# A change to a kernel

A Trainium2 kernel in raw Bass. Each change is traced through the code before it is run; then its result is given, and at the end why.

## The inputs

From the reference program:

~~~python
D_MODEL = 1024
BATCH = 1
SEQ = 128
DEPTH = 1
DEC_BATCH = 1
DEC_SEQ = 256
PAST_LEN = 128
GRID_W = 64
N_HEADS = 16
QK_NOPE_DIM = 64
QK_ROPE_DIM = 32
V_DIM = 64
Q_LORA = 384
KV_LORA = 256
ROPE_BASE = 10000.0
Q_BLOCK = 128
ATTN_SCALE = 1.0 / math.sqrt(QK_NOPE_DIM + QK_ROPE_DIM)
CONV_C = D_MODEL
CONV_K = 31
CONV_PAD = CONV_K // 2
N_EXPERTS = 64
TOP_K = 8
N_GROUPS = 8
TOPK_GROUPS = 4
EXPERT_FF = 256
ROUTED_SCALE = 2.5
EPS = 1e-6
N_MOD = 6
IN_COLS = Q_LORA + KV_LORA + QK_ROPE_DIM + 2 * CONV_C + 2 * D_MODEL
SPLITS = [Q_LORA, Q_LORA + KV_LORA, Q_LORA + KV_LORA + QK_ROPE_DIM,
          Q_LORA + KV_LORA + QK_ROPE_DIM + 2 * CONV_C]
kernel_name = "hybrid_mla_conformer_moe_dit_step"
_drawn_inputs = setup_inputs
def setup_inputs(seed: int = 0) -> dict:
    key = jax.random.key(seed)
    ks = iter(jax.random.split(key, 40))
    def nrm(shape, scale=1.0):
        return jax.random.normal(next(ks), shape, jnp.float32) * scale
    def gain(shape):
        return 1.0 + 0.05 * jax.random.normal(next(ks), shape, jnp.float32)
    L, D = DEPTH, D_MODEL
    return {
        'x_prompt': nrm((BATCH, SEQ, D)),
        'x_sample': nrm((DEC_BATCH, DEC_SEQ, D)),
        'cache_ckv': nrm((DEC_BATCH, L, PAST_LEN, KV_LORA)),
        'cache_krope': nrm((DEC_BATCH, L, PAST_LEN, QK_ROPE_DIM)),
        'c': nrm((DEC_BATCH, D)),
        'c_ctx': nrm((D,)),
        'mod_w': nrm((L, D, N_MOD * D), 0.5 * D ** -0.5),
        'mod_b': nrm((L, N_MOD * D), 0.02),
        'norm1_g': gain((L, D)),
        'w_in': nrm((L, D, IN_COLS), D ** -0.5),
        'q_norm_g': gain((L, Q_LORA)),
        'w_uq': nrm((L, Q_LORA, N_HEADS * (QK_NOPE_DIM + QK_ROPE_DIM)), Q_LORA ** -0.5),
        'kv_norm_g': gain((L, KV_LORA)),
        'w_ukv': nrm((L, KV_LORA, N_HEADS * (QK_NOPE_DIM + V_DIM)), KV_LORA ** -0.5),
        'w_o_attn': nrm((L, N_HEADS * V_DIM, D), (N_HEADS * V_DIM) ** -0.5),
        'conv_w': nrm((L, CONV_K, CONV_C), CONV_K ** -0.5),
        'conv_b': nrm((L, CONV_C), 0.02),
        'conv_ln_g': gain((L, CONV_C)),
        'conv_ln_b': nrm((L, CONV_C), 0.02),
        'w_pw2': nrm((L, CONV_C, D), CONV_C ** -0.5),
        'w_out': nrm((L, D, D), D ** -0.5),
        'norm2_g': gain((L, D)),
        'router_w': nrm((L, D, N_EXPERTS), D ** -0.5),
        'router_bias': nrm((L, N_EXPERTS), 0.01),
        'exp_w_gate': nrm((L, N_EXPERTS, D, EXPERT_FF), D ** -0.5),
        'exp_w_up': nrm((L, N_EXPERTS, D, EXPERT_FF), D ** -0.5),
        'exp_w_down': nrm((L, N_EXPERTS, EXPERT_FF, D), EXPERT_FF ** -0.5),
        'sh_w_gate': nrm((L, D, EXPERT_FF), D ** -0.5),
        'sh_w_up': nrm((L, D, EXPERT_FF), D ** -0.5),
        'sh_w_down': nrm((L, EXPERT_FF, D), EXPERT_FF ** -0.5),
        'final_g': gain((D,)),
    }
def setup_inputs(seed=0):
    import zlib
    import numpy as np
    out = dict(_drawn_inputs(seed))
    spreads = {}
    factors = {'cache_ckv': 3.012,
     'cache_krope': 4.772,
     'q_norm_g': 8.0,
     'conv_b': 4.098,
     'conv_ln_g': 2.872,
     'conv_ln_b': 4.268}
    for name, (base, spread) in spreads.items():
        noise = np.random.default_rng([zlib.crc32(name.encode()), seed]).standard_normal(out[name].shape)
        drawn = base * np.exp(spread * noise) if base else spread * noise
        out[name] = __import__('jax').numpy.asarray(drawn.astype(out[name].dtype))
    for name, factor in factors.items():
        out[name] = (out[name] * factor).astype(out[name].dtype)
    return out
~~~

## The kernel

This version passes the check below. Parts that the changes do not touch are left out, as marked.

~~~python
from contextlib import ExitStack
import concourse.bass as bass
from concourse import mybir
F32 = mybir.dt.float32
F32R = mybir.dt.float32r
I32 = mybir.dt.int32
ALU = mybir.AluOpType
ACT = mybir.ActivationFunctionType
AX = mybir.AxisListType.X
P = 128
D = 1024
KD = D // P
NT = 3
# ... lines 14 to 16 left out
H, ND, VD = 16, 64, 64
HD = ND + RD
SCALE = float(HD) ** -0.5
LATW = QL + KVL + RD
CK = 31
PAD = CK // 2
CW = 400
ZW = CW + CK - 1
NE, FF, TOPK, NG = 64, 256, 8, 8
EPS = 1e-6
# ... lines 27 to 29 left out
IW = 2048
NRAW, NHL = 4, 3
UNROLL = 8
NO_TOKEN = 4096
def constants():
# ... lines 35 to 38 left out
    pick = np.zeros((P, 2))
    pick[[2, 3, 4], 0] = 1
    pick[[0, 1, 4], 1] = 1
# ... lines 42 to 50 left out
    at, n = {}, 0
    for k, v in parts.items():
        at[k] = (n, n + v.shape[1])
        n += v.shape[1]
    return np.concatenate([np.asarray(v, np.float32) for v in parts.values()], axis=1), at
def front_items():
    it = [("mod", b, h) for b in range(4) for h in range(2)]
    it += [("lat", b, h) for b in range(2) for h in range(2)]
# ... lines 59 to 61 left out
    it += [("uk",), ("uv",)]
    it += [("mod", b, h) for b in range(4, 12) for h in range(2)]
    it += [("wo", j) for j in range(4)]
    it += [("pw2", j) for j in range(4)]
    it += [("wout", b, h) for b in range(2) for h in range(2)]
# ... lines 67 to 75 stand in the diff
        if j == 1:
            g += [("qnT", c) for c in range(3)] + [("ckT", c) for c in range(2)]
    g += [("gl", j) for j in range(16)]
    g += [("uq", b, t) for b in range(3) for t in range(NT)]
    g += [("krT",)]
# ... lines 81 to 83 left out
    for h in range(H + 3):
# ... lines 85 to 88 left out
        if h < H and h % 2 == 0:
            g += [("mod", 4 + h // 2)]
# ... lines 91 to 108 left out
def hybrid_step(nc, x_prompt, x_sample, cache_ckv, cache_krope, c, c_ctx, mod_w, mod_b, norm1_g, w_in,
                q_norm_g, w_uq, kv_norm_g, w_ukv, w_o_attn, conv_w, conv_b, conv_ln_g, conv_ln_b, w_pw2,
                w_out, norm2_g, router_w, router_bias, exp_w_gate, exp_w_up, exp_w_down,
                sh_w_gate, sh_w_up, sh_w_down, final_g, consts, at,
                y_prompt, y_sample, new_ckv, new_krope):
    items = front_items()
    item_no = {n: i for i, n in enumerate(items)}
    NI = len(items)
# ... lines 117 to 119 left out
    with ExitStack() as ctx:
        base = 16512
        def sb(name, shape, off_kb, dt=F32):
            return nc.alloc_sbuf_tensor_at(name, shape, dt, offset=base + int(off_kb * 1024))
        def sem(name):
            return ctx.enter_context(nc.semaphore(name))
        def dram(name, shape):
# ... lines 127 to 132 stand in the diff
        CN = consts.shape[1]
        con = sb("con", [P, CN], A)
        vt = sb("vt", [P, 64], A + 3.625)
        cwt = sb("cwt", [P, KD * CK], A + 3.875)
        stat = sb("stat", [P, 64], A + 5)
# ... lines 138 to 146 left out
        x = sb("x", [P, NT, D], A + 8)
# ... lines 148 to 152 left out
        lat = sb("lat", [P, NT + 1, LATW], A + 65)
# ... lines 154 to 158 left out
        modr1 = sb("modr1", [5, 4 * 512], A + 109)
        xn = sb("xn", [P, NT, D], A + 97)
        junk = sb("junk", [P, D], A + 117)
        vrow = sb("vrow", [P, P], A + 121)
        cwrow = sb("cwrow", [CK, D], A + 121.5)
# ... lines 164 to 235 left out
        fgr = sb("fgr", [P, D], A + 105)
        tjunk = sb("tjunk", [P, 512], A + 109)
        tout = [sb(f"tout{i}", [P, D], A + 113 + 4 * i) for i in range(2)]
        sig_d = dram("sig_d", [16, P, T])
        h2_d = dram("h2_d", [T, D])
        x1_d = dram("x1_d", [P, NT, D])
        g2_d = dram("g2_d", [P, 2, D])
        y_d = dram("y_d", [T * TOPK, D])
        sh_d = dram("sh_d", [P, NT, D])
# ... lines 245 to 250 left out
        def cst_of(name, rows=P):
            a, b = at[name]
            return con[0:rows, a:b]
        ident, before, ones, iota = (cst_of(n) for n in ("ident", "before", "ones", "iota"))
        cosv = cst_of("cos").rearrange("p (t a f) -> p t a f", t=2, a=2)
        sinv = cst_of("sin").rearrange("p (t a f) -> p t a f", t=2, a=2)
# ... lines 257 to 266 stand in the diff
        seq = {"a": 0, "v": 0, "p": 0}
        vt_done, cst_done = sem("vt_done"), sem("cst_done")
        ssq_done, rms_v, rms_a, rstd_done, xn_done = (sem(n) for n in ("ssq_done", "rms_v", "rms_a", "rstd_done", "xn_done"))
        ab1_done, pos_done, var_step, pv_half = sem("ab1_done"), sem("pos_done"), sem("var_step"), sem("pv_half")
        f_done, fhi_done, flo_done = sem("f_done"), sem("fhi_done"), sem("flo_done")
# ... lines 272 to 280 left out
        mod_done = sem("mod_done")
# ... lines 282 to 316 left out
        def got(eng, g):
            b, n = use[g]
            eng.wait_ge(filled[b], n + 1)
            return psum[b]
# ... lines 321 to 343 left out
        halves = [n for n in items if n[0] in ("mod", "lat", "wout", "shgu") and n[-1] == 0]
        def wait_used(eng, i):
            n = items[i]
# ... lines 347 to 350 left out
            if kind in ("lat", "uq", "wout"):
                last = (kind, a, 2)
            elif kind in ("gate", "wo", "pw2"):
                last = ({"gate": "gl"}.get(kind, kind), 2 * a + 1)
            else:
                last = {"mod": ("mod", a), "conv": ("cg", a), "uk": ("uk", 7), "uv": ("uv", 3, 1),
                        "router": ("rt", 2), "shgu": ("shgu", 2), "shd": ("shd", 2, 1)}[kind]
            got(eng, last)
        def wait_pt_used(eng, h):
            if h % 2:
                got(eng, ("pv", h // 2))
# ... lines 362 to 369 stand in the diff
            return eng.value_load(rounds_i[0:1, 0:1], min_val=NE // UNROLL - 2, max_val=ROUNDS * NE // UNROLL - 2) + 1
        def in_order(eng, step):
            eng.wait_ge(rtab_done, 1)
            last = rounds_of(eng)
            for k in range(UNROLL):
# ... lines 375 to 385 left out
        def item_shape(n):
            return {"mod": (4, 512), "lat": (4, 336), "conv": (8, 256), "gate": (8, 256), "uq": (3, 512),
                    "uk": (2, 1024), "uv": (2, 1024), "wo": (8, 256), "pw2": (8, 256), "wout": (4, 512),
                    "router": (8, 64), "shgu": (4, 512), "shd": (2, 1024)}[n[0]]
        def cut(tile, n):
            k, w = item_shape(n)
            return tile[:, 0:k * w].rearrange("p (k n) -> p k n", k=k)
        def hl(n):
            i = (item_no[n] - NI) % NHL
            return cut(hi[i], n), cut(lo[i], n)
        def cond_of(t):
            return 0 if t == 0 else 1
# ... lines 398 to 412 stand in the diff
                    _, b, h = n
                    return mod_w[0, 512 * h:512 * h + 512, 512 * b:512 * b + 512]
                if kind == "lat":
                    _, b, h = n
                    return w_in[0, 512 * h:512 * h + 512, 336 * b:336 * b + 336]
                if kind == "gate":
                    return w_in[0, :, LATW + 2048 + 256 * n[1]:LATW + 2048 + 256 * n[1] + 256]
                if kind == "uq":
                    return w_uq[0, :, 512 * n[1]:512 * n[1] + 512]
                if kind in ("wo", "pw2"):
                    return {"wo": w_o_attn, "pw2": w_pw2}[kind][0, :, 256 * n[1]:256 * n[1] + 256]
                if kind == "wout":
                    _, b, h = n
                    return w_out[0, 512 * h:512 * h + 512, 512 * b:512 * b + 512]
# ... lines 427 to 468 stand in the diff
                    sp.wait_ge(sgs_out[1], 16 * 8)
                    sp.wait_ge(pv_out, KD)
                    sp.dma_start(siga[:, :, :], sig_d[0:8].rearrange("j p t -> p j t")).then_inc(siga_in, 16)
                    sp.dma_start(sigc[:, :, :], sig_d[8:16].rearrange("j p t -> p j t")).then_inc(sigc_in, 16)
                if items[i] == ("wout", 0, 1):
# ... lines 474 to 494 left out
            def load_down(i, k):
# ... lines 496 to 499 left out
                sp.dma_start(raw[s][:, :], sv).then_inc(xraw_in[s], 16)
# ... lines 501 to 505 left out
            sp.wait_ge(lo_done, NI - 2)
            load_gate_up(0, 0)
            sp.wait_ge(lo_done, NI - 1)
            load_down(0, 0)
            sp.wait_ge(lo_done, NI)
# ... lines 511 to 540 left out
            for t in range(NT):
                sp.wait_ge(y_done, t + 1)
                dst = y_prompt[0] if t == 0 else y_sample[0, (t - 1) * P:t * P, :]
                sp.dma_start(dst, tout[t % 2][:, :]).then_inc(y_out[t % 2], 16)
# ... lines 545 to 548 left out
        def _(pool):
            pool.memset(zb[:, :, :], 0.0).then_inc(zpad_done, 1)
            pool.wait_ge(latn_done, 2 * NT)
            pool.dma_start(new_ckv[0, 0], lat[:, 0, QL:QL + KVL]).then_inc(cks_out, 16)
            pool.dma_start(new_krope[0, 0], lat[:, 0, QL + KVL:LATW]).then_inc(cks_out, 16)
            pool.wait_ge(krT_done, 1)
            pool.tensor_copy(kT[ND:HD, 1:H, :], kT[ND:HD, 0:1, :].to_broadcast([RD, H - 1, 512])).then_inc(krep_done, 1)
            pool.wait_ge(xn_done, NT)
            pool.dma_start(modr2[4:5, :], mod_b[:, 2048:6144]).then_inc(biasrow2_in, 16)
# ... lines 558 to 594 left out
                gather(0, k)
            in_order(pool, step)
        @block.scalar
        def _(act):
            def split(i):
# ... lines 600 to 610 stand in the diff
            link(act, "a", act.activation(silc[:, :], vt[:, V_C:V_C + 16], ACT.Silu))
            for cc in range(2):
# ... lines 613 to 640 stand in the diff
            for b in range(2):
                split(item_no[("lat", b, 0)] + 2)
                split(item_no[("lat", b, 1)] + 2)
                for t in range(NT):
                    p = got(act, ("lat", b, t))
                    act.activation(lat[:, t, 336 * b:336 * b + 336], p[:, 0:336], ACT.Copy).then_inc(lat_done, 1)
            act.wait_ge(lat_done, 2 * NT)
            for t in range(NT):
                act.activation(junk[:, 0:QL], lat[:, t, 0:QL], ACT.Square, accum_out=stat[:, 16 + t:17 + t]).then_inc(ssq_done, 1)
                act.wait_ge(ssq_done, NT + 2 * t + 1)
                act.activation(junk[:, 0:KVL], lat[:, t, QL:QL + KVL], ACT.Square, accum_out=stat[:, 19 + t:20 + t]).then_inc(ssq_done, 1)
                act.wait_ge(ssq_done, NT + 2 * t + 2)
            act.wait_ge(rms_v, 2)
            act.activation(stat[:, 32:38], stat[:, 24:30], ACT.Sqrt).then_inc(rms_a, 1)
            for j in range(KD):
                split(item_no[("conv", j)] + 2)
# ... lines 657 to 660 left out
                if j == 1:
                    for k in range(3):
                        act.wait_ge(f_done, KD + k + 1)
                        act.activation(qnh[:, k, :], ftmp[:, k % 2, :], ACT.Copy).then_inc(fhi_done, 1)
                    for k in range(2):
                        p = got(act, ("ckT", k))
                        act.activation(ckh[:, k, :], p[:, :], ACT.Copy).then_inc(fhi_done, 1)
# ... lines 668 to 680 left out
            for b in range(3):
                split(item_no[("uq", b)] + 2)
                for t in range(NT):
                    p = got(act, ("uq", b, t))
                    act.activation(qtok[:, t, 512 * b:512 * b + 512], p[:, :], ACT.Copy).then_inc(qtok_done, 1)
# ... lines 686 to 691 left out
            act.activation(kT[ND:HD, 0, :], p[0:RD, :], ACT.Copy).then_inc(krT_done, 1)
            for i in range(8):
                p = got(act, ("uk", i))
                act.activation(kT[0:ND, 2 * i, :], p[0:ND, :], ACT.Copy).then_inc(kT_done, 1)
                act.activation(kT[0:ND, 2 * i + 1, :], p[ND:P, :], ACT.Copy).then_inc(kT_done, 1)
            for h in range(0, H, 2):
                p = got(act, ("qT", h))
                act.activation(qT[:, h, :], p[0:HD, 0:T], ACT.Copy).then_inc(qT_act, 1)
            split(item_no[("uv",)] + 2)
            for kt in range(4):
                for b in range(2):
                    p = got(act, ("uv", kt, b))
                    act.activation(V[:, kt, 512 * b:512 * b + 512], p[:, :], ACT.Copy).then_inc(v_done, 1)
            def exps(h):
                for t in range(NT):
# ... lines 707 to 711 left out
                    act.activation(pr[:, h % 3, a:a + w], p[:, 0:w], ACT.Exp, scale=SCALE,
                                   bias=mx[:, h % 2, t:t + 1],
                                   accum_out=mx[:, h % 2, 4 + t:5 + t]).then_inc(exp_done, 1)
            for h in range(H + 4):
                if h < H:
                    exps(h)
                if h >= 4 and h % 2 == 0:
                    i = (h - 4) // 2
                    p = got(act, ("pv", i))
                    act.activation(aT[:, i, :], p[:, 0:T], ACT.Copy).then_inc(pv_out, 1)
# ... lines 722 to 726 left out
                if 2 <= h < H + 2:
# ... lines 728 to 730 left out
                    act.activation(pT[:, 0:512], p[:, :], ACT.Copy).then_inc(pTv_done, 1)
                    p = got(act, ("pT", h - 2, 1))
                    act.activation(pT[:, 512:896], p[:, 0:384], ACT.Copy).then_inc(pTa_done, 1)
            act.wait_ge(pv_out, KD)
            for k in range(KD):
                act.activation(aTh[:, k, :], aT[:, k, :], ACT.Copy).then_inc(ahi_done, 1)
            split(item_no[("wo", 0)] + 2)
            for k in range(KD):
# ... lines 739 to 741 left out
                act.activation(sq[:, k % 2, :], conv_out(k), ACT.Square).then_inc(sq_done, 1)
            split(item_no[("wo", 1)] + 2)
            act.wait_ge(lnv_done, 1)
            act.activation(sq[:, 1, :], sq[:, 0, :], ACT.Sqrt).then_inc(lns_done, 1)
            for k in range(KD):
# ... lines 747 to 749 left out
                for a, b, o in ((0, P, 0), (P + PAD, P + PAD + 2 * P, P)):
                    act.activation(zf[:, k % 2, o:o + b - a], conv_out(k)[:, a:b], ACT.Silu,
                                   scale=vt[:, V_LG + k:V_LG + k + 1], bias=vt[:, V_LB + k:V_LB + k + 1]).then_inc(zf_done, 1)
                act.wait_ge(zf_done, 2 * k + 2)
                act.activation(swished(k), zf[:, k % 2, :], ACT.Copy).then_inc(znh_done, 1)
            for j in (2, 3):
                split(item_no[("wo", j)] + 2)
            for j in range(4):
                split(item_no[("pw2", j)] + 2)
                for k in (2 * j, 2 * j + 1):
                    act.wait_ge(m_done, KD + k + 1)
                    act.activation(mh[:, k, :], m[:, k, :], ACT.Copy).then_inc(mh_done, 1)
            def rows_of(v, dst):
                for cc in range(2):
                    for b in range(2):
                        p = got(act, ("bc", v, cc, b))
                        act.activation(dst[:, cc, 512 * b:512 * b + 512], p[:, :], ACT.Copy).then_inc(bc_a, 1)
# ... lines 767 to 771 left out
            for t in range(NT):
# ... lines 773 to 775 left out
                act.activation(junk2[:, :], x1[:, t, :], ACT.Square, accum_out=stat[:, 40 + t:41 + t]).then_inc(ssq2_done, 1)
                act.wait_ge(r2v, t + 1)
                act.activation(stat[:, 48 + t:49 + t], stat[:, 44 + t:45 + t], ACT.Sqrt).then_inc(r2a, 1)
            rows_of(5, g2)
            for k in range(KD):
                p = got(act, ("h2T", k))
                act.activation(h2h[:, k, :], p[:, 0:T], ACT.Copy).then_inc(h2h_done, 1)
# ... lines 783 to 788 left out
            for t in range(NT):
                p = got(act, ("shgu", t))
                act.activation(shs[:, t, :], p[:, 0:FF], ACT.Silu).then_inc(shs_done, 1)
            def gate_up_hi(i, k, q):
# ... lines 793 to 796 left out
                src = raw[s][:, :].rearrange("p (w k n) -> p k w n", w=2, k=4)
                dst = hi[s][:, :].rearrange("p (k w n) -> p k w n", w=2, k=4)
                act.activation(dst, src, ACT.Copy).then_inc(ghi_done, 1)
            def down_hi(i, k):
# ... lines 801 to 804 left out
                act.activation(hi[s][:, :], raw[s][:, :], ACT.Copy).then_inc(dhi_done, 1)
            def turn_hi(i, k):
# ... lines 807 to 810 left out
                for b in range(2):
                    act.activation(xgh[k % 2][:, 4 * b:4 * b + 4, :],
                                   psum[2 + b][:, :].rearrange("p (k n) -> p k n", k=4), ACT.Copy).then_inc(xgh_done, 1)
            def gate_act(i, k):
# ... lines 815 to 818 left out
                act.activation(sg[:, :], psum[k % 2][:, 0:FF], ACT.Silu).then_inc(sg_done, 1)
            def hidden_hi(i, k):
# ... lines 821 to 824 left out
                act.activation(hdh[k % 2][:, :], psum[4][:, 0:FF], ACT.Copy).then_inc(hdh_done, 1)
            def rows_out(i, k):
# ... lines 827 to 831 left out
                act.activation(ys[k % 2][:, 512:D], psum[7][:, :], ACT.Copy).then_inc(ys_done, 1)
# ... lines 833 to 850 left out
            for t in range(NT):
                p = got(act, ("shT", t))
                act.activation(shTh[:, t, :], p[:, 0:FF], ACT.Copy).then_inc(shTh_done, 1)
            act.wait_ge(x1_out, 16)
            act.wait_ge(h2_done, NT)
            for t in range(NT):
                for b in range(2):
                    p = got(act, ("shd", t, b))
                    act.activation(shy[:, t, 512 * b:512 * b + 512], p[:, :], ACT.Copy).then_inc(shy_done, 1)
# ... lines 860 to 863 left out
            for t in range(NT):
                for b in range(2):
# ... lines 866 to 869 left out
                    act.activation(tjunk[:, :], tsum[t % 2][:, 512 * b:512 * b + 512], ACT.Square,
                                   accum_out=stat[:, 16 + n:17 + n]).then_inc(tss_done, 1)
                act.wait_ge(trv, t + 1)
                act.activation(stat[:, 60 + t:61 + t], stat[:, 57 + t:58 + t], ACT.Sqrt).then_inc(tra, 1)
        @block.vector
        def _(dve):
            def split(i):
                if i >= NI:
                    return
# ... lines 879 to 885 stand in the diff
                dve.tensor_tensor(cst[:, :].rearrange("p (k r) -> p k r", r=4)[:, :, 2 * cc + 1],
                                  silc[:, 8 * cc:8 * cc + 8],
# ... lines 888 to 905 stand in the diff
            for cc in range(2):
                dve.scalar_tensor_tensor(out=abv[:, 0, cc, :], in0=pv[:, 1, cc, :], scalar=1.0,
                                         in1=vt[:, V_G1:V_G1 + 8], op0=ALU.add, op1=ALU.mult).then_inc(ab1_done, 1)
# ... lines 909 to 914 stand in the diff
                for cc, a, b in ((0, 0, TC), (1, TC, T)):
                    ins = dve.tensor_scalar(ftmp[:, k % 2, a:b], p[:, a:b], abv[:, 0, cc, k:k + 1],
                                            abv[:, 1, cc, k:k + 1], ALU.mult, ALU.add)
                ins.then_inc(f_done, 1)
                if k:
                    dve.wait_ge(fhi_done, k)
                    dve.tensor_tensor(hTl[:, k - 1, :], ftmp[:, (k - 1) % 2, :], hTh[:, k - 1, :].bitcast(F32),
                                      ALU.subtract).then_inc(flo_done, 1)
            dve.wait_ge(fhi_done, KD)
            dve.tensor_tensor(hTl[:, KD - 1, :], ftmp[:, (KD - 1) % 2, :], hTh[:, KD - 1, :].bitcast(F32),
                              ALU.subtract).then_inc(flo_done, 1)
            for b in range(2):
                split(item_no[("lat", b, 0)] + 2)
                split(item_no[("lat", b, 1)] + 2)
            dve.wait_ge(small_in, 64)
            dve.wait_ge(ssq_done, 3 * NT)
            link(dve, "v", dve.tensor_scalar(stat[:, 24:27], stat[:, 16:19], 1.0 / QL, EPS, ALU.mult, ALU.add))
            dve.tensor_scalar(stat[:, 27:30], stat[:, 19:22], 1.0 / KVL, EPS, ALU.mult, ALU.add).then_inc(rms_v, 1)
            dve.wait_ge(rms_a, 2)
            dve.reciprocal(stat[:, 32:38], stat[:, 32:38]).then_inc(rstd_done, 1)
            dve.wait_ge(rstd_done, 2)
            for t in range(NT):
                dve.tensor_scalar(lat[:, t, 0:QL], lat[:, t, 0:QL], stat[:, 32 + t:33 + t], None, ALU.mult).then_inc(latn_done, 1)
                dve.scalar_tensor_tensor(out=lat[:, t, QL:QL + KVL], in0=lat[:, t, QL:QL + KVL],
                                         scalar=stat[:, 35 + t:36 + t], in1=gkv[:, :],
                                         op0=ALU.mult, op1=ALU.mult).then_inc(latn_done, 1)
# ... lines 941 to 956 left out
            dve.tensor_copy(kr[:, 0:RD], lat[:, 0, QL + KVL:LATW]).then_inc(kr_done, 1)
            taps = [(2 * q + n % 2, n // 2) for q in range(KD // 2) for n in range(2 * CK)]
            tap_no = {}
            def conv_tap(j, k):
                src, dst = zb[:, j + 1, k:k + CW], conv_out(j)
                wk = cwt[:, CK * j + k:CK * j + k + 1]
                if k == 0:
                    dve.wait_ge(z_done, j + 1)
                    if j >= 2:
                        dve.wait_ge(conv_step, tap_no[j - 2, CK - 1])
                        dve.wait_ge(conv_step, tap_no[j - j % 2 - 1, CK - 1])
# ... lines 968 to 981 left out
            for j in range(KD):
# ... lines 983 to 990 left out
                if j == 1:
                    for k in range(3):
                        p = got(dve, ("qnT", k))
                        dve.wait_ge(flo_done, KD + k - 1)
                        dve.tensor_scalar(ftmp[:, k % 2, :], p[:, 0:T], vt[:, V_QG + k:V_QG + k + 1], None,
                                          ALU.mult).then_inc(f_done, 1)
                        dve.wait_ge(fhi_done, KD + k + 1)
                        dve.tensor_tensor(qnl[:, k, :], ftmp[:, k % 2, :], qnh[:, k, :].bitcast(F32),
                                          ALU.subtract).then_inc(flo_done, 1)
                    for k in range(2):
                        p = got(dve, ("ckT", k))
                        dve.wait_ge(fhi_done, KD + 3 + k + 1)
                        dve.tensor_tensor(ckl[:, k, :], p[:, :], ckh[:, k, :].bitcast(F32),
                                          ALU.subtract).then_inc(flo_done, 1)
# ... lines 1005 to 1022 left out
            dve.tensor_copy(stat[:, 52:53], stat[:, 12:13]).then_inc(qrope_done, 1)
# ... lines 1024 to 1030 left out
            for h in range(H + 1):
                if h < H:
                    for t in range(NT):
# ... lines 1034 to 1040 left out
                        dve.tensor_scalar(mx[:, h % 2, t:t + 1], mx[:, h % 2, 8 + t:9 + t], -SCALE, None,
                                          ALU.mult).then_inc(nmax_done, 1)
# ... lines 1043 to 1058 left out
            def gated(k):
                p = got(dve, ("wo", k))
                dve.tensor_tensor(m[:, k, :], p[:, 0:T], siga[:, k, :], ALU.mult).then_inc(m_done, 1)
            p = got(dve, ("mean",))
            dve.wait_ge(conv_step, KD * CK)
            for k in range(KD):
                dve.scalar_tensor_tensor(out=conv_out(k), in0=p[:, 0:CW], scalar=-1.0 / D, in1=conv_out(k),
                                         op0=ALU.mult, op1=ALU.add).then_inc(cen_done, 1)
# ... lines 1067 to 1073 left out
            dve.tensor_scalar(sq[:, 0, :], p[:, 0:CW], 1.0 / D, EPS, ALU.mult, ALU.add).then_inc(lnv_done, 1)
            dve.wait_ge(lns_done, 1)
            link(dve, "v", dve.reciprocal(lnr[:, :], sq[:, 1, :]))
            for k in range(KD):
                dve.tensor_tensor(conv_out(k), conv_out(k), lnr[:, :], ALU.mult).then_inc(zn_done, 1)
# ... lines 1079 to 1092 left out
            for j in range(4):
                split(item_no[("pw2", j)] + 2)
                for k in (2 * j, 2 * j + 1):
                    p = got(dve, ("pw2", k))
                    link(dve, "v", dve.tensor_tensor(mt[:, k % 2, :], p[:, 0:T], sigc[:, k, :], ALU.mult))
                    dve.tensor_tensor(m[:, k, :], m[:, k, :], mt[:, k % 2, :], ALU.add).then_inc(m_done, 1)
# ... lines 1099 to 1101 left out
            for cc in range(2):
                for b in range(2):
                    g = ("bc", 4, cc, b)
                    p = got(dve, g)
                    dve.scalar_tensor_tensor(out=a2[:, cc, 512 * b:512 * b + 512], in0=p[:, :], scalar=1.0,
                                             in1=g2row[:, 512 * b:512 * b + 512], op0=ALU.add,
                                             op1=ALU.mult).then_inc(bc_v, 1)
            def normed2(t):
                dve.wait_ge(ssq2_done, t + 1)
                dve.tensor_scalar(stat[:, 44 + t:45 + t], stat[:, 40 + t:41 + t], 1.0 / D, EPS, ALU.mult, ALU.add).then_inc(r2v, 1)
# ... lines 1112 to 1119 left out
                dve.tensor_tensor(v, v, b2[:, cc, :].rearrange("t (p c) -> t p c", c=KD), ALU.add).then_inc(h2_done, 1)
            dve.wait_ge(xr_in, 32)
            dve.wait_ge(bc_a, 8)
            for b in range(2):
                split(item_no[("wout", b, 0)] + 2)
                split(item_no[("wout", b, 1)] + 2)
                for t in range(NT):
# ... lines 1127 to 1132 left out
                    dve.tensor_tensor(x1[:, t, cols], x1[:, t, cols], xt[:, u, :], ALU.add).then_inc(x1_done, 1)
# ... lines 1134 to 1205 left out
            def list_of(i, k):
# ... lines 1207 to 1215 left out
                dve.tensor_reduce(gsl[:, k % UNROLL:k % UNROLL + 1], p[:, 2:4], AX, ALU.add).then_inc(list_done, 1)
# ... lines 1217 to 1222 left out
            dve.tensor_scalar(rounds_i[:, :], rounds_f[:, 3:4], float(NE // UNROLL), -2.0, ALU.mult, ALU.add).then_inc(rtab_done, 1)
            for t in range(NT):
# ... lines 1225 to 1227 left out
                dve.tensor_tensor(shh[:, t, :], p[:, FF:2 * FF], shs[:, t, :], ALU.mult).then_inc(shh_done, 1)
# ... lines 1229 to 1237 left out
            def gate_up_lo(i, k, q):
                j, s = i * UNROLL + k, 3 * (k % 2) + q
                dve.wait_ge(ghi_done, 2 * j + (q + 1))
                src = raw[s][:, :].rearrange("p (w k n) -> p k w n", w=2, k=4)
                h, l = (v[s][:, :].rearrange("p (k w n) -> p k w n", w=2, k=4) for v in (hi, lo))
                dve.tensor_tensor(l, src, h.bitcast(F32), ALU.subtract).then_inc(glo_done, 1)
            def down_lo(i, k):
                j, s = i * UNROLL + k, 3 * (k % 2) + 2
                dve.wait_ge(dhi_done, j + 1)
                dve.tensor_tensor(lo[s][:, :], raw[s][:, :], hi[s][:, :].bitcast(F32), ALU.subtract).then_inc(dlo_done, 1)
# ... lines 1248 to 1254 left out
            def hidden(i, k):
# ... lines 1256 to 1259 left out
                dve.scalar_tensor_tensor(out=hd[k % 2][:, :], in0=psum[k % 2][:, FF:2 * FF],
                                         scalar=gsl[:, k % UNROLL:k % UNROLL + 1], in1=sg[:, :],
                                         op0=ALU.mult, op1=ALU.mult).then_inc(hd_done, 1)
# ... lines 1263 to 1292 left out
            def summed(n):
# ... lines 1294 to 1303 left out
                dve.tensor_tensor(ts, ts, sl[:, TOPK, :], ALU.add).then_inc(tsum_done, 1)
# ... lines 1305 to 1308 left out
                dve.tensor_tensor(ts, ts, tx[t % 2][:, cols], ALU.add).then_inc(t2_done, 1)
            def normed(t):
# ... lines 1311 to 1313 left out
                dve.tensor_scalar(stat[:, 57 + t:58 + t], stat[:, 54 + t:55 + t], 1.0 / D, EPS, ALU.mult, ALU.add).then_inc(trv, 1)
# ... lines 1315 to 1318 left out
                dve.scalar_tensor_tensor(out=tout[t % 2][:, :], in0=tsum[t % 2][:, :], scalar=stat[:, 60 + t:61 + t],
                                         in1=fgr[:, :], op0=ALU.mult, op1=ALU.mult).then_inc(y_done, 1)
# ... lines 1321 to 1326 left out
        def _(pe):
            order = iter(groups)
            def begin(g):
                assert next(order) == g, g
                b, n = use[g]
                if n:
                    pe.wait_ge(*read_by(groups[8 * (n - 1) + b]))
                return psum[b]
            def end(g, ins):
                ins.then_inc(filled[use[g][0]], 1)
# ... lines 1337 to 1340 left out
            def item(n):
                pe.wait_ge(lo_done, item_no[n] + 1)
                return hl(n)
            def turn(out, src):
                n = src.shape[0]
                return pe.transpose(out, src, ident[0:n, 0:n])
            def mod_half(p, b, h):
                wh, wl = item(("mod", b, h))
                for k in range(4):
                    c4 = cst[:, 4 * (4 * h + k):4 * (4 * h + k) + 4]
                    pe.matmul(p[0:4, :], c4, wh[:, k, :], start=(h == 0 and k == 0), stop=False)
                    ins = pe.matmul(p[0:4, :], c4, wl[:, k, :], start=False, stop=(h == 1 and k == 3))
                if h == 0:
# ... lines 1354 to 1399 stand in the diff
                p = begin(g)
                for k in range(KD):
                    ins = mm3(p[:, 0:T], wh[:, k, col:col + P], wl[:, k, col:col + P], ah(k) if callable(ah) else ah[:, k, :], al[:, k, :],
                              k == 0, k == KD - 1)
                end(g, ins)
            for j in range(KD):
# ... lines 1406 to 1408 left out
                if j == 1:
                    pe.wait_ge(latn_done, 2 * NT)
                    for k in range(3):
                        p = begin(("qnT", k))
                        for t in range(NT):
                            ins = turn(p[:, P * t:P * t + P], lat[:, t, P * k:P * k + P])
                        end(("qnT", k), ins)
                    pe.wait_ge(small_in, 64)
                    for k in range(2):
                        p = begin(("ckT", k))
                        for t in range(4):
                            ins = turn(p[:, P * t:P * t + P], lat[:, t, QL + P * k:QL + P * k + P])
# ... lines 1421 to 1425 left out
            pe.wait_ge(flo_done, KD + 5)
# ... lines 1427 to 1509 left out
            pe.wait_ge(conv_step, KD * CK)
# ... lines 1511 to 1532 left out
            pe.wait_ge(mod_done, 12)
            pe.wait_ge(biasrow2_in, 16)
            a, _ = at["pick_rows"]
# ... lines 1536 to 1547 left out
            for b in range(2):
                ps = [begin(("wout", b, t)) for t in range(NT)]
                for h in range(2):
                    wh, wl = item(("wout", b, h))
                    for t in range(NT):
                        for k in range(4):
                            kk = 4 * h + k
# ... lines 1555 to 1576 left out
            def shared_half(h):
                wh, wl = item(("shgu", h))
                for t in range(NT):
                    for k in range(4):
                        kk = 4 * h + k
# ... lines 1582 to 1644 left out
            def gate_up(i, k):
# ... lines 1646 to 1649 left out
                for q in range(2):
# ... lines 1651 to 1653 left out
                    for c4 in range(4):
                        kk = 4 * q + c4
# ... lines 1656 to 1699 left out
def kernel(**inputs):
# ... lines 1701 to 1704 left out
    table, at = constants()
# ... lines 1706 to 1711 left out
    consts = nc.dram_tensor("in_constants_dram", table.shape, F32, kind="ExternalInput").ap()
# ... lines 1713 to 1716 left out
~~~

## The check

Each version is built for the chip and then run in the instruction-level simulator with its race detector on. The run must end, and the outputs must be finite and agree with the reference within bounds. A version can fail by a data race, a semaphore race, a deadlock, NaN or inf, wrong values, a read of memory that it has not written, or a refusal by the build. The simulator fills memory that was never written with NaN and refuses most reads of bytes that still belong to an earlier tile. The race detector takes semaphore waits and drains, with what follows from them, as order. Queue order serves between TensorE's matmuls and transposes, except in the row-tile case below; on another engine it does not order a compute instruction's write after an earlier compute instruction's read, whatever the distance. It also counts as data races, when nothing orders them, two engines on one PSUM bank and 32-partition quadrant, reads included; two matmuls from different row tiles of one tiling mode into one bank and quadrant; and two Pool instructions in which different Q7 cores both read or both write the same 16 partitions, the cores being counted from each operand's start partition. A wait on an engine's compute instruction covers its earlier compute instructions. Most reads of SBUF or PSUM bytes last written under another tensor's name are refused, padding included.

## Change 1, to the kernel above

~~~diff
--- before.py
+++ after.py
@@ -67,9 +67,8 @@
     it += [("router",), ("shgu", 0), ("shgu", 1), ("shd",)]
     return it
 def psum_groups():
-    g = [("vt",), ("cw",)]
-    g += [("mod", b) for b in range(4)] + [("modc",)]
-    g += [("hT", c) for c in range(KD)]
+    g = [("vt",), ("mod", 0), ("cw",), ("mod", 1), ("modc",), ("mod", 2)]
+    g += [("hT", c) for c in range(5)] + [("mod", 3)] + [("hT", c) for c in range(5, KD)]
     g += [("lat", b, t) for b in range(2) for t in range(NT)]
     for j in range(KD):
         g += [("ca", j), ("cg", j)]
@@ -127,6 +126,7 @@
             return nc.dram_tensor(name, shape, F32, kind="Internal").ap()
         psum = [ctx.enter_context(nc.psum_tensor(f"bank{i}", [P, 512], F32)) for i in range(8)]
         raw = [sb(f"raw{i}", [P, IW], 8 * i) for i in range(4)]
+        mraw = [sb(f"mraw{i}", [P, IW], 80 + 65 + 8 * i) for i in range(4)]
         hi = [sb(f"hi{i}", [P, IW], 32 + 8 * i, F32R) for i in range(3)]
         lo = [sb(f"lo{i}", [P, IW], 56 + 8 * i, F32R) for i in range(3)]
         A = 80
@@ -257,10 +257,11 @@
         token = cst_of("token")
         V_G1, V_CB, V_LG, V_LB, V_QG, V_C = 0, 8, 16, 24, 32, 35
         small_in = sem("small_in")
-        rows_in = sem("rows_in")
+        rows_in, con_in, cw_in = sem("rows_in"), sem("con_in"), sem("cw_in")
         x_in = sem("x_in")
         biasrow1_in, biasrow2_in = sem("biasrow1_in"), sem("biasrow2_in")
-        raw_in = [sem(f"raw_in{i}") for i in range(6)]
+        raw_in = [sem(f"raw_in{i}") for i in range(4)]
+        mraw_in = [sem(f"mod_raw_in{i}") for i in range(4)]
         hi_done, lo_done, half_used = sem("hi_done"), sem("lo_done"), sem("half_used")
         filled = [sem(f"bank_filled{i}") for i in range(8)]
         act_seq, dve_seq, pool_seq = sem("act_seq"), sem("dve_seq"), sem("pool_seq")
@@ -362,8 +363,12 @@
             else:
                 eng.wait_ge(pv_half, h // 2 + 1)
         loads = {"conv": 2, "uk": 2, "uv": 2, "shgu": 2}
-        def raw_count(i):
-            return 16 * sum(loads.get(items[q][0], 1) for q in range(i % NRAW, i + 1, NRAW))
+        def raw_of(i):
+            if 4 <= i < 8:
+                return mraw[i - 4], mraw_in[i - 4], 16
+            s = (i - NI) % NRAW
+            held = [q for q in range(i % NRAW, i + 1, NRAW) if not 4 <= q < 8]
+            return raw[s], raw_in[s], 16 * sum(loads.get(items[q][0], 1) for q in held)
         def uses(i, k):
             return i * (UNROLL // 2) + (k // 2 + 1)
         def rounds_of(eng):
@@ -398,15 +403,6 @@
         block = ctx.enter_context(nc.Block())
         @block.sync
         def _(sp):
-            sp.dma_start(con[:, :], consts).then_inc(rows_in, 16)
-            for src, r in ((norm1_g, V_G1), (conv_b, V_CB), (conv_ln_g, V_LG), (conv_ln_b, V_LB),
-                           (q_norm_g, V_QG)):
-                n = src.shape[-1] // P
-                sp.dma_start(vrow[r:r + n, :], src[0].rearrange("(a b) -> a b", b=P)).then_inc(rows_in, 16)
-            sp.dma_start(vrow[V_C:V_C + 8, :], c[0].rearrange("(a b) -> a b", b=P)).then_inc(rows_in, 16)
-            sp.dma_start(vrow[V_C + 8:V_C + 16, :], c_ctx.rearrange("(a b) -> a b", b=P)).then_inc(rows_in, 16)
-            sp.dma_start(cwrow[:, :], conv_w[0]).then_inc(rows_in, 16)
-            sp.dma_start(modr1[4:5, :], mod_b[:, 0:2048]).then_inc(biasrow1_in, 16)
             def src_of(n):
                 kind = n[0]
                 if kind == "mod":
@@ -427,42 +423,46 @@
                 return None
             def load(i):
                 n = items[i]
-                s = (i - NI) % NRAW
-                if i >= NRAW:
+                tile, landed, _ = raw_of(i)
+                if i >= 12:
                     sp.wait_ge(lo_done, i - NRAW + 1)
-                dst = cut(raw[s], n)
+                elif i >= 8:
+                    sp.wait_ge(lo_done, i - 7)
+                dst = cut(tile, n)
                 src = src_of(n)
                 if src is not None:
-                    sp.dma_start(dst, src.rearrange("(k p) n -> p k n", p=P)).then_inc(raw_in[s], 16)
+                    sp.dma_start(dst, src.rearrange("(k p) n -> p k n", p=P)).then_inc(landed, 16)
                 elif n[0] == "conv":
                     j = n[1]
                     for half in range(2):
                         a = LATW + 1024 * half + P * j
                         sp.dma_start(dst[:, :, P * half:P * half + P],
-                                     w_in[0, :, a:a + P].rearrange("(k p) n -> p k n", p=P)).then_inc(raw_in[s], 16)
+                                     w_in[0, :, a:a + P].rearrange("(k p) n -> p k n", p=P)).then_inc(landed, 16)
                 elif n[0] in ("uk", "uv"):
                     o = 0 if n[0] == "uk" else ND
                     w = w_ukv[0].rearrange("(k p) (h n) -> p k h n", p=P, h=H)
                     for k in range(2):
                         sp.dma_start(dst[:, k, :].rearrange("p (h n) -> p h n", h=H),
-                                     w[:, k, :, o:o + ND]).then_inc(raw_in[s], 16)
+                                     w[:, k, :, o:o + ND]).then_inc(landed, 16)
                 elif n[0] == "router":
-                    sp.dma_start(dst, router_w[0].rearrange("(p k) n -> p k n", k=KD)).then_inc(raw_in[s], 16)
+                    sp.dma_start(dst, router_w[0].rearrange("(p k) n -> p k n", k=KD)).then_inc(landed, 16)
                 elif n[0] == "shgu":
                     for w, src2 in enumerate((sh_w_gate, sh_w_up)):
                         v = src2[0].rearrange("(p k) n -> p k n", k=KD)[:, 4 * n[1]:4 * n[1] + 4, :]
-                        sp.dma_start(dst[:, :, FF * w:FF * w + FF], v).then_inc(raw_in[s], 16)
+                        sp.dma_start(dst[:, :, FF * w:FF * w + FF], v).then_inc(landed, 16)
                 elif n[0] == "shd":
-                    sp.dma_start(dst, sh_w_down[0].rearrange("(p k) n -> p k n", k=2)).then_inc(raw_in[s], 16)
-            for i in range(4):
-                load(i)
+                    sp.dma_start(dst, sh_w_down[0].rearrange("(p k) n -> p k n", k=2)).then_inc(landed, 16)
+            load(0)
             sp.dma_start(x[:, 0, :], x_prompt[0]).then_inc(x_in, 16)
             sp.dma_start(x[:, 1:3, :], x_sample[0].rearrange("(t p) d -> p t d", p=P)).then_inc(x_in, 16)
+            for i in range(1, 12):
+                load(i)
+            sp.wait_ge(lo_done, 6)
             sp.dma_start(gkv[:, :], kv_norm_g.partition_broadcast(P)).then_inc(small_in, 16)
             sp.dma_start(rbias[:, :], router_bias.partition_broadcast(P)).then_inc(small_in, 16)
             sp.dma_start(lat[:, 3, QL:QL + KVL], cache_ckv[0, 0]).then_inc(small_in, 16)
             sp.dma_start(kr[:, 3 * RD:4 * RD], cache_krope[0, 0]).then_inc(small_in, 16)
-            for i in range(4, NI):
+            for i in range(12, NI):
                 load(i)
                 if items[i] == ("wo", 3):
                     sp.wait_ge(sgs_out[0], 16 * 8)
@@ -600,11 +600,23 @@
                 if i >= NI:
                     return
                 n = items[i]
-                act.wait_ge(raw_in[(i - NI) % NRAW], raw_count(i))
+                tile, landed, count = raw_of(i)
+                act.wait_ge(landed, count)
                 if i >= NHL:
                     wait_used(act, i - NHL)
                 k, w = item_shape(n)
-                act.activation(hi[(i - NI) % NHL][:, 0:k * w], raw[(i - NI) % NRAW][:, 0:k * w], ACT.Copy).then_inc(hi_done, 1)
+                act.activation(hi[(i - NI) % NHL][:, 0:k * w], tile[:, 0:k * w], ACT.Copy).then_inc(hi_done, 1)
+            ident_a, ident_b = at["ident"]
+            act.dma_start(con[:, ident_a:ident_b], consts[:, ident_a:ident_b]).then_inc(rows_in, 16)
+            act.dma_start(vrow[V_C:V_C + 8, :], c[0].rearrange("(a b) -> a b", b=P)).then_inc(rows_in, 16)
+            act.dma_start(vrow[V_C + 8:V_C + 16, :], c_ctx.rearrange("(a b) -> a b", b=P)).then_inc(rows_in, 16)
+            for src, r in ((norm1_g, V_G1), (conv_b, V_CB), (conv_ln_g, V_LG), (conv_ln_b, V_LB),
+                           (q_norm_g, V_QG)):
+                n = src.shape[-1] // P
+                act.dma_start(vrow[r:r + n, :], src[0].rearrange("(a b) -> a b", b=P)).then_inc(rows_in, 16)
+            act.dma_start(modr1[4:5, :], mod_b[:, 0:2048]).then_inc(biasrow1_in, 16)
+            act.dma_start(con[:, ident_b:CN], consts[:, ident_b:CN]).then_inc(con_in, 16)
+            act.dma_start(cwrow[:, :], conv_w[0]).then_inc(cw_in, 16)
             p = got(act, ("vt",))
             act.activation(vt[:, 0:51], p[:, 0:51], ACT.Copy).then_inc(vt_done, 1)
             act.wait_ge(vt_done, 1)
@@ -613,28 +625,36 @@
                 ins = act.activation(cst[:, :].rearrange("p (k r) -> p k r", r=4)[:, :, 2 * cc],
                                      silc[:, 8 * cc:8 * cc + 8], ACT.Copy)
                 ins.then_inc(cst_done, 1)
-            p = got(act, ("cw",))
-            act.activation(cwt[:, :], p[:, 0:KD * CK], ACT.Copy).then_inc(vt_done, 1)
-            split(0)
-            split(1)
             def mod_rows(b, dst):
                 g = ("mod", b)
                 p = got(act, g)
                 act.activation(dst, p[0:4, :], ACT.Copy).then_inc(mod_done, 1)
-            for b in range(4):
-                split(item_no[("mod", b, 0)] + 2)
-                split(item_no[("mod", b, 1)] + 2)
+            def early_rows(b):
                 mod_rows(b, modr1[0:4, 512 * b:512 * b + 512])
-                if b == 0:
-                    act.wait_ge(x_in, 32)
-                    for t in range(NT):
-                        if t:
-                            act.wait_ge(ssq_done, t)
-                        act.activation(junk[:, :], x[:, t, :], ACT.Square,
-                                       accum_out=stat[:, t:t + 1]).then_inc(ssq_done, 1)
-                if b == 1:
-                    act.wait_ge(rms_v, 1)
-                    act.activation(stat[:, 8:11], stat[:, 4:7], ACT.Sqrt).then_inc(rms_a, 1)
+            split(0)
+            act.wait_ge(x_in, 32)
+            for t in range(NT):
+                if t:
+                    act.wait_ge(ssq_done, t)
+                act.activation(junk[:, :], x[:, t, :], ACT.Square,
+                               accum_out=stat[:, t:t + 1]).then_inc(ssq_done, 1)
+            split(1)
+            act.wait_ge(rms_v, 1)
+            act.activation(stat[:, 8:11], stat[:, 4:7], ACT.Sqrt).then_inc(rms_a, 1)
+            split(2)
+            split(3)
+            early_rows(0)
+            p = got(act, ("cw",))
+            act.activation(cwt[:, :], p[:, 0:KD * CK], ACT.Copy).then_inc(vt_done, 1)
+            split(4)
+            split(5)
+            early_rows(1)
+            split(6)
+            split(7)
+            early_rows(2)
+            split(8)
+            early_rows(3)
+            split(9)
             for c8 in range(KD):
                 act.wait_ge(f_done, c8 + 1)
                 act.activation(hTh[:, c8, :], ftmp[:, c8 % 2, :], ACT.Copy).then_inc(fhi_done, 1)
@@ -879,7 +899,8 @@
                 n = items[i]
                 dve.wait_ge(hi_done, i + 1)
                 k, w = item_shape(n)
-                dve.tensor_tensor(lo[(i - NI) % NHL][:, 0:k * w], raw[(i - NI) % NRAW][:, 0:k * w],
+                tile, _, _ = raw_of(i)
+                dve.tensor_tensor(lo[(i - NI) % NHL][:, 0:k * w], tile[:, 0:k * w],
                                   hi[(i - NI) % NHL][:, 0:k * w].bitcast(F32), ALU.subtract).then_inc(lo_done, 1)
             dve.wait_ge(cst_done, 2)
             for cc in range(2):
@@ -888,18 +909,16 @@
                                   cst[:, :].rearrange("p (k r) -> p k r", r=4)[:, :, 2 * cc].bitcast(F32),
                                   ALU.subtract).then_inc(cst_done, 1)
             split(0)
+            dve.wait_ge(ssq_done, NT)
+            dve.tensor_scalar(stat[:, 4:7], stat[:, 0:3], 1.0 / D, EPS, ALU.mult, ALU.add).then_inc(rms_v, 1)
             split(1)
-            for i in range(8):
-                split(i + 2)
-                if i == 1:
-                    dve.wait_ge(ssq_done, NT)
-                    dve.tensor_scalar(stat[:, 4:7], stat[:, 0:3], 1.0 / D, EPS, ALU.mult, ALU.add).then_inc(rms_v, 1)
-                if i == 3:
-                    dve.wait_ge(rms_a, 1)
-                    dve.reciprocal(stat[:, 12:15], stat[:, 8:11]).then_inc(rstd_done, 1)
-                    dve.wait_ge(rstd_done, 1)
-                    for t in range(NT):
-                        dve.tensor_scalar(xn[:, t, :], x[:, t, :], stat[:, 12 + t:13 + t], None, ALU.mult).then_inc(xn_done, 1)
+            dve.wait_ge(rms_a, 1)
+            dve.reciprocal(stat[:, 12:15], stat[:, 8:11]).then_inc(rstd_done, 1)
+            dve.wait_ge(rstd_done, 1)
+            for t in range(NT):
+                dve.tensor_scalar(xn[:, t, :], x[:, t, :], stat[:, 12 + t:13 + t], None, ALU.mult).then_inc(xn_done, 1)
+            for i in range(2, 9):
+                split(i)
             p = got(dve, ("modc",))
             pv = p[:, 0:32].rearrange("p (v k c) -> p v c k", v=2, c=2)
             abv = ab1[:, :].rearrange("p (v c k) -> p v c k", v=2, c=2)
@@ -909,6 +928,8 @@
             dve.tensor_copy(abv[:, 1, :, :], pv[:, 0, :, :]).then_inc(ab1_done, 1)
             dve.wait_ge(ab1_done, 3)
             for k in range(KD):
+                if k == 3:
+                    split(9)
                 p = got(dve, ("hT", k))
                 if k >= 2:
                     dve.wait_ge(flo_done, k - 1)
@@ -1354,46 +1375,64 @@
                     ins.then_inc(half_used, 1)
                 else:
                     end(("mod", b), ins)
-            pe.wait_ge(rows_in, 16 * 9)
+            pe.wait_ge(rows_in, 16 * 8)
             p = begin(("vt",))
             end(("vt",), turn(p[:, 0:51], vrow[0:51, :]))
+            def column_part(b):
+                pe.wait_ge(mod_done, b + 1)
+                for k4 in range(4):
+                    q = 4 * b + k4
+                    ins = pe.matmul(columns[:, 2 * q:2 * q + 2], modr1[0:5, P * q:P * q + P], cst_of("pick", 5),
+                                    start=True, stop=True)
+                return ins
+            def turn_hidden_rows(k):
+                p = begin(("hT", k))
+                for t in range(NT):
+                    ins = turn(p[:, P * t:P * t + P], xn[:, t, P * k:P * k + P])
+                end(("hT", k), ins)
+            pe.wait_ge(cst_done, 4)
+            p = begin(("mod", 0))
+            mod_half(p, 0, 0)
+            mod_half(p, 0, 1)
+            pe.wait_ge(cw_in, 16)
             p = begin(("cw",))
             for k in range(KD):
                 ins = turn(p[:, CK * k:CK * k + CK], cwrow[:, P * k:P * k + P])
             end(("cw",), ins)
-            pe.wait_ge(cst_done, 4)
-            for b in range(4):
-                p = begin(("mod", b))
-                for h in range(2):
-                    mod_half(p, b, h)
-            pe.wait_ge(mod_done, 4)
+            p = begin(("mod", 1))
+            mod_half(p, 1, 0)
+            columns = begin(("modc",))
+            pe.wait_ge(con_in, 16)
             pe.wait_ge(biasrow1_in, 16)
-            p = begin(("modc",))
-            for v in range(2):
-                for k in range(KD):
-                    ins = pe.matmul(p[:, 2 * (KD * v + k):2 * (KD * v + k) + 2],
-                                    modr1[0:5, D * v + P * k:D * v + P * k + P], cst_of("pick", 5),
-                                    start=True, stop=True)
-            end(("modc",), ins)
+            column_part(0)
+            mod_half(p, 1, 1)
+            p = begin(("mod", 2))
+            mod_half(p, 2, 0)
+            column_part(1)
+            mod_half(p, 2, 1)
             pe.wait_ge(xn_done, NT)
-            for k in range(KD):
-                p = begin(("hT", k))
-                for t in range(NT):
-                    ins = turn(p[:, P * t:P * t + P], xn[:, t, P * k:P * k + P])
-                end(("hT", k), ins)
+            for k in range(5):
+                turn_hidden_rows(k)
+            p = begin(("mod", 3))
+            mod_half(p, 3, 0)
+            column_part(2)
+            mod_half(p, 3, 1)
+            end(("modc",), column_part(3))
+            for k in range(5, KD):
+                turn_hidden_rows(k)
             for b in range(2):
                 ps = [begin(("lat", b, t)) for t in range(NT)]
                 for h in range(2):
                     wh, wl = item(("lat", b, h))
-                    for t in range(NT):
-                        for k in range(4):
-                            kk = 4 * h + k
-                            if b == 0 and t == 0:
-                                pe.wait_ge(flo_done, kk + 1)
+                    for k in range(4):
+                        kk = 4 * h + k
+                        if b == 0:
+                            pe.wait_ge(flo_done, kk + 1)
+                        for t in range(NT):
                             ins = mm3(ps[t][:, 0:336], hTh[:, kk, P * t:P * t + P], hTl[:, kk, P * t:P * t + P],
                                       wh[:, k, :], wl[:, k, :], kk == 0, kk == 7)
-                        if h:
-                            end(("lat", b, t), ins)
+                            if kk == 7:
+                                end(("lat", b, t), ins)
                     if not h:
                         ins.then_inc(half_used, 1)
             def by_channel(g, wh, wl, col, ah, al):
~~~

### Trace

1. The hunks in order:
   - `psum_groups`: the first 15 groups are reordered, so banks change.
   - `mraw`: four 8 KiB tiles at A+65 to A+97.
   - Semaphores: `con_in`, `cw_in`, `mraw_in[4]` are new; `raw_in` goes from 6 to 4.
   - `raw_of` replaces `raw_count`; items 4 to 7 use `mraw`.
   - The SP constant loads are removed; `load` gets new waits; `small_in` loads move behind `lo_done` 6.
   - ACT: constant loads are issued here; splits and row copies are reordered.
   - DVE: `raw_of`, earlier norm, splits 2 to 8, then split 9 at `k == 3`.
   - PE: `column_part`, `turn_hidden_rows`, reordered groups, and the lat loop with k outside t.

2. Banks. The list is vt 0, mod0 1, cw 2, mod1 3, modc 4, mod2 5, hT0 6, hT1 7, hT2 to hT4 as 8 to 10, mod3 11, hT5 to hT7 as 12 to 14. That is 15 entries as before, so lat still begins at index 15. PE's `begin` order is vt, mod0, cw, mod1, modc, mod2, hT0-4, mod3, hT5-7, which satisfies `assert next(order) == g`. `groups[8 * (n - 1) + b]` indicates bank = index mod 8. Reuse: hT2 follows vt, hT3 mod0, hT4 cw, mod3 mod1, hT5 modc, hT6 mod2, hT7 hT0. The table `read_by` is left out, but its likely counters keep their order: `vt_done` gets vt then cw, and `mod_done` gets b = 0, 1, 2, 3.

3. Accumulation. The columns go to bank 4 while mod1, mod2 and mod3 are open in banks 3, 5 and 3. Could `start=True` there clear an open sum? The Trainium skill's PSUM page limits the clearing to the bank written, and no open sum lies in bank 4. Each column pair is a complete group of its own, cleared bits leave data in place, and q runs 0 to 15, filling columns 0 to 31, which DVE reads as `p[:, 0:32]` after `end(("modc",), column_part(3))`. The index `P * q` equals the old `D * v + P * k`.

4. Raw slots. The listed kinds give NI = 65 (24 mod, 4 lat, 8 conv, 8 gate, 3 uq, uk, uv, 4 wo, 4 pw2, 4 wout, router, 2 shgu, shd). Item 0 uses slot 3, items 1 to 3 use slots 0 to 2, and items 8 to 11 use 3, 0, 1, 2. Load 8 waits `lo_done` 1 and load 11 waits 4: exactly the former holders. Load 12 waits 9, item 8. Counts: item 8 holds [0, 8], so 32. Item 12, a conv by the later order, holds [0, 8, 12], so 16*(1+1+2) = 64. Items 4 to 7 have one DMA each and wait 16 on their own semaphore. Each second load on a semaphore is issued after the first wait was met, because `lo_done` follows `hi_done`, which follows that wait. No increments are mixed.

5. Constants. `rows_in` gets ident, c, c_ctx and five rows: 8 DMAs, and PE waits `16 * 8`. vrow rows 0 to 50 are all written. cwrow is read after `cw_in`, pick after `con_in`, and modr1 row 4 after `biasrow1_in`. All belong to the ACT queue, which may start DMAs. Other con readers follow PE groups that come after `con_in`. Columns before `ident_a` would be unwritten if ident were not first in `parts`; that dictionary is left out, and nothing printed shows it elsewhere.

6. Deadlock walk, first trips. ACT waits vt, then split 0, squares, split 1. DVE's `rms_v` needs `ssq_done` 3 and split 0: met. ACT takes `rms_a`, split 2, then split 3 with `half_used` 1, which PE gives after `lo_done` 1 and `cst_done` 4. early_rows(0) needs mod0, so `lo_done` 2: met by DVE's split 1, which precedes its wait on `rms_a`. cw needs only its DMA and bank 2.

7. Middle trip. Split 4 needs mod0. Split 5 needs `half_used` 2, from mod_half(1, 0) with `lo_done` 3. PE's column_part(0) needs `mod_done` 1, already given before split 4. mod_half(1, 1) needs `lo_done` 4. early_rows(1) follows. PE's mod_half(2, 0) needs `lo_done` 5, column_part(1) needs `mod_done` 2, mod_half(2, 1) needs 6. Split 6 needs mod1, split 7 needs `half_used` 3, early_rows(2) needs mod2. All are met in that order.

8. Last trip. hT0 to hT4 need `xn_done` 3 and vt, mod0, cw read: met. mod3 needs mod1 read, `lo_done` 7 and 8, with column_part(2) on `mod_done` 3. Split 8 needs mod2, early_rows(3) needs mod3, and column_part(3) needs `mod_done` 4. Split 9 needs `half_used` 4. DVE passes splits 2 to 8, then modc, then hT0 onward; hT5 waits for modc to be read, which DVE does before any hT. `split(9)` at k = 3 finds `hi_done` 10 already posted before ACT's c8 loop. Split 10 then needs mod3, and split 11 `half_used` 5. No cycle. SP's wait for `lo_done` 6 depends only on loads already issued.

9. Lat loop. Three banks 7, 0, 1 accumulate interleaved; `kk == 0` starts each, and `kk == 7` ends each t with its own last matmul. `flo_done` kk+1 covers both halves of the hidden rows. For the second half, item 9 is needed: DVE gives `lo_done` 10 at k = 3, before needing any lat result.

10. `mraw` against its neighbours. lat is 4*672*4 = 10752 bytes, A+65 to A+75.5, inside mraw0 and mraw1 (items 4, 5). The cache DMA into `lat[:, 3]` follows `sp.wait_ge(lo_done, 6)`, so both splits of item 5 and earlier are finished. ACT's lat writes follow PE's `lo_done` 10. lat is read only where rewritten under its own name. mraw ends at A+97, where xn starts, and modr1, junk, vrow and cwrow lie above.

11. What else lies in A+75.5 to A+97? Lines 154 to 158 are left out. Does Pool's unwaited `pool.memset(zb[:, :, :], 0.0)` land there? The printed lines do not place zb. The same goes for gkv and kr under `lo_done` 6. No overlap is shown. Later tiles there, such as qnh, would be written after item 7's split.

12. Names. `raw_in[4]` and `raw_in[5]` have no printed use; the expert loads count on `xraw_in`. `raw_count` has no printed use left.

13. No fault is shown. The riskiest access is the load into `mraw` at A+65 to A+97; on lat it is closed by `sp.wait_ge(lo_done, 6)` and PE's `lo_done` 10. The remaining doubt is an early write by a tile whose address is left out, which would be a data race. The forecast is a pass.

Verdict before the run: it passes the check (chance of passing: 75 in 100).

### Result

The version passed the check. It also gave the right result on a Trainium2 chip.

## Why change 1 passed

A near version failed with a data race:

~~~text
RaceCondition: Single-core race (core 0)
WRITE(lat_82) without proper synchronization with prior op READ(mraw1_54) which is Activation instruction #27, but this WRITE is only synchronized with Activation instructions through #23. The current op is SDMA packets on HWDGE queue of SP (qSPDynamicHW) engines 0,1,2,3,4,5,6,7,8,9,10,11,12,13,14,15 (#16 on engine 0).
Prior Instruction I-1268 : ACT Activation wait:S[half_used]>=2 out=[dt.float32r@hi0_57_set:[[2048, 128], [1, 2048]]] in=[dt.float32@mraw1_54_set:[[2048, 128], [1, 2048]], 0, 1, 0] func=ActivationFunctionType.Copy  update:S[hi_done]++1
[cut]
~~~

From that version to this one:

~~~diff
--- before.py
+++ after.py
@@ -458,4 +458,5 @@
             for i in range(1, 12):
                 load(i)
+            sp.wait_ge(lo_done, 6)
             sp.dma_start(gkv[:, :], kv_norm_g.partition_broadcast(P)).then_inc(small_in, 16)
             sp.dma_start(rbias[:, :], router_bias.partition_broadcast(P)).then_inc(small_in, 16)
~~~

The easiest place to break is the new overlay. `lat` starts at `A + 65`, and `mraw` puts four 8 KiB tiles from the same address. Row 3 of `lat` starts at 3 * 672 * 4 = 8064 bytes, so `lat[:, 3, QL:QL + KVL]` covers bytes 9600 to 10624, inside `mraw1`, which starts at byte 8192. `raw_of` gives `mraw1` to item 5.

In the near version the last SP wait before the cache load was load 11's `sp.wait_ge(lo_done, i - 7)`, value 4. That covers items 0 to 3 only. The message names the pair: `WRITE(lat_82)` against `READ(mraw1_54)`, Activation instruction #27, which waits `half_used` 2 and writes `hi0`. Item 5 fits: it waits on item 2, the first half of mod1, and uses hi slot (5 - 65) % 3 = 0.

`sp.wait_ge(lo_done, 6)` covers item 5. DVE's `lo_done` 6 is its own read of `mraw1`, and it follows `dve.wait_ge(hi_done, i + 1)`, value 6, so ACT's read is finished too.

The rule, from the code's addresses and the message: a DMA reusing bytes under another name needs a semaphore wait covering their last readers when these are compute instructions of other engines. Before change 1 no `mraw` shared those bytes. The version also passed on the chip; the near version on a chip: not run.

The trace in hindsight. Step 10 decided it: it placed `lat` over `mraw0` and `mraw1` and closed the cache load with `sp.wait_ge(lo_done, 6)`, exactly the line whose absence failed in the near version. Recounted and holding: 15 groups and their banks, 8 increments on `rows_in`, 10752 bytes of `lat`, and the `half_used` values 1 to 5.

NI = 65 and item 12 as a conv in step 4, `ident` first in step 5, `read_by` in step 2 and the place of `zb` in step 11 rested on left-out lines. The pass settles that no early write met `mraw` in the simulator and that the constants read were loaded.

To carry over. When staging tiles are laid over a later tensor, find for every DMA into that tensor the highest staging item whose bytes it covers, and check that the issuing queue waits for that item's last reader, not merely for its own previous buffer reuse.
